# A change to a kernel

A Trainium2 kernel in Tile. Each change is traced through the code before it is run; then its result is given, and at the end why.

## The inputs

From the reference program:

~~~python
D_MODEL = 1024
BATCH = 1
SEQ = 512
DEPTH = 1
CHUNK = 64
MIX_WIDTH = D_MODEL
CONV_WIDTH = MIX_WIDTH // 2
CONV_HEADS = 8
CONV_K = 3
POOL_WIDTH = MIX_WIDTH - CONV_WIDTH
POOL_WINDOWS = (2, 4, 8, 16)
POOL_GROUPS = len(POOL_WINDOWS)
POOL_GW = POOL_WIDTH // POOL_GROUPS
IN_PROJ = 3 * CONV_WIDTH + POOL_WIDTH
N_GROUPS = 4
EXPERTS_PER_GROUP = 8
TOP_K_EXPERTS = 2
D_EXPERT = D_MODEL // 4
PLE_DIM = 256
LN_EPS = 1e-5
DEEPNORM_ALPHA = (2.0 * DEPTH) ** 0.25
DEEPNORM_BETA = (8.0 * DEPTH) ** -0.25
kernel_name = "hybrid_conv_pool_hmoe_deepnorm_block"
_drawn_inputs = setup_inputs
def setup_inputs(seed: int = 0) -> dict:
    key = jax.random.key(seed)
    ks = jax.random.split(key, 26)
    f32 = jnp.float32
    nrm = lambda k, shape, s: (jax.random.normal(k, shape, f32) * s)
    E = EXPERTS_PER_GROUP
    return {
        "x": nrm(ks[0], (BATCH, SEQ, D_MODEL), 1.0),
        "p": nrm(ks[1], (DEPTH, BATCH, SEQ, PLE_DIM), 1.0),
        "ln_in_g": 1.0 + nrm(ks[2], (D_MODEL,), 0.02),
        "ln_in_b": nrm(ks[3], (D_MODEL,), 0.02),
        "w_in": nrm(ks[4], (DEPTH, D_MODEL, IN_PROJ), D_MODEL ** -0.5),
        "conv_w": nrm(ks[5], (DEPTH, CONV_K, CONV_WIDTH), CONV_K ** -0.5),
        "conv_b": nrm(ks[6], (DEPTH, CONV_WIDTH), 0.02),
        "pool_w": nrm(ks[7], (DEPTH, POOL_GROUPS, POOL_GW, POOL_GW), POOL_GW ** -0.5),
        "pool_scale": 1.0 + nrm(ks[8], (DEPTH, POOL_WIDTH), 0.02),
        "w_out": nrm(ks[9], (DEPTH, MIX_WIDTH, D_MODEL), MIX_WIDTH ** -0.5 * DEEPNORM_BETA),
        "ln1_g": 1.0 + nrm(ks[10], (DEPTH, D_MODEL), 0.02),
        "ln1_b": nrm(ks[11], (DEPTH, D_MODEL), 0.02),
        "w_rg": nrm(ks[12], (DEPTH, D_MODEL, N_GROUPS), D_MODEL ** -0.5),
        "b_rg": nrm(ks[13], (DEPTH, N_GROUPS), 0.01),
        "w_re": nrm(ks[14], (DEPTH, N_GROUPS, D_MODEL, E), D_MODEL ** -0.5),
        "b_re": nrm(ks[15], (DEPTH, N_GROUPS, E), 0.01),
        "w_gate": nrm(ks[16], (DEPTH, N_GROUPS, E, D_MODEL, D_EXPERT), D_MODEL ** -0.5),
        "w_up": nrm(ks[17], (DEPTH, N_GROUPS, E, D_MODEL, D_EXPERT), D_MODEL ** -0.5),
        "w_down": nrm(ks[18], (DEPTH, N_GROUPS, E, D_EXPERT, D_MODEL), D_EXPERT ** -0.5 * DEEPNORM_BETA),
        "w_pg": nrm(ks[19], (DEPTH, D_MODEL, D_MODEL), D_MODEL ** -0.5),
        "b_pg": nrm(ks[20], (DEPTH, D_MODEL), 0.02),
        "w_ple": nrm(ks[21], (DEPTH, PLE_DIM, D_MODEL), PLE_DIM ** -0.5 * DEEPNORM_BETA),
        "ln2_g": 1.0 + nrm(ks[22], (DEPTH, D_MODEL), 0.02),
        "ln2_b": nrm(ks[23], (DEPTH, D_MODEL), 0.02),
    }
def setup_inputs(seed=0):
    import zlib
    import numpy as np
    out = dict(_drawn_inputs(seed))
    spreads = {}
    factors = {'conv_b': 5.587,
     'pool_scale': 6.178,
     'b_rg': 31.277,
     'b_re': 17.923,
     'b_pg': 29.514,
     'ln2_g': 8.036,
     'ln2_b': 8.24,
     'ln_in_b': 3.905}
    for name, (base, spread) in spreads.items():
        noise = np.random.default_rng([zlib.crc32(name.encode()), seed]).standard_normal(out[name].shape)
        drawn = base * np.exp(spread * noise) if base else spread * noise
        out[name] = __import__('jax').numpy.asarray(drawn.astype(out[name].dtype))
    for name, factor in factors.items():
        out[name] = (out[name] * factor).astype(out[name].dtype)
    return out
~~~

## The kernel

This version passes the check below. Parts that the changes do not touch are left out, as marked.

~~~python
import numpy as np
from contextlib import ExitStack
import concourse.bass as bass
import concourse.tile as tile
from concourse import mybir
from concourse.bass import ds
from concourse._compat import with_exitstack
F32 = mybir.dt.float32
F32R = mybir.dt.float32r
BF16 = mybir.dt.bfloat16
F16 = mybir.dt.float16
U32 = mybir.dt.uint32
I32 = mybir.dt.int32
AF = mybir.ActivationFunctionType
OP = mybir.AluOpType
AX = mybir.AxisListType
PSUM = bass.MemoryType.PSUM
DRAM = bass.MemoryType.DRAM
P = 128
T = 512
NC = T // P
D = 1024
KD = D // P
E = 32
EPG = 8
NG = 4
F = 256
CK = 3
WINDOWS = (2, 4, 8, 16)
ALPHA = 2.0 ** 0.25
EPS = 1e-5
NST = 4
SEQ = 'qhpqhpqpppp'
_Q = [tuple((18 + 4 * i + j, 32) for j in range(4)) for i in range(3)]
_H = [((4, 96), (30, 32)), ((5, 96), (31, 32))]
_P = [((6 + 2 * i, 64), (7 + 2 * i, 64)) for i in range(6)]
ORDER_S = [((0, 64), (1, 64)), ((2, 64), (3, 64))] + [{"q": _Q, "h": _H, "p": _P}[k].pop(0) for k in SEQ]
def _layout():
    slots, cap, g0 = [], {}, {}
    def slot(*lanes):
        s = len(slots)
        q, out = 0, []
        for r, w in lanes:
            cap[r], g0[r] = w, s * P + q
            while w:
                m = 64 if (w >= 64 and q % 64 == 0) else 32
                out.append((q, m, r))
                q += m
                w -= m
        slots.append(out)
    for lanes in ORDER_S:
        slot(*lanes)
    return slots, [cap[r] for r in range(E)], [g0[r] for r in range(E)]
SLOTS, CAP, G0 = _layout()
NS = len(SLOTS)
NOV = 8
# ... lines 57 to 64 left out
NPAR = _n
NPA = _c["lb"].stop
ROWS = ("ln_in_g", "ln_in_b", "ln1_g", "ln1_b", "ln2_g", "ln2_b", "b_pg")
BIG = 8192.0
# ... lines 69 to 83 left out
    key = np.array([2.0 ** 23 - 2.0 ** 16 * e if e < NST else 32 - e for e in range(E)])
# ... lines 85 to 113 left out
def block_kernel(ctx: ExitStack, tc: tile.TileContext, I, out):
    nc = tc.nc
    V, A, G, PE, SP = nc.vector, nc.scalar, nc.gpsimd, nc.tensor, nc.sync
    const = ctx.enter_context(tc.tile_pool(name="const", bufs=1))
    p1 = ctx.enter_context(tc.tile_pool(name="p1", bufs=1))
    small = ctx.enter_context(tc.tile_pool(name="small", bufs=1))
    ps = ctx.enter_context(tc.tile_pool(name="ps", bufs=1, space=PSUM))
    dram = ctx.enter_context(tc.tile_pool(name="dram", bufs=1, space=DRAM))
# ... lines 122 to 124 left out
    def pst(tag, nm="", shape=(P, 512), dt=F32):
        _pi[0] += 1
        banks[tag].append(banks[tag].pop(0))
        return ps.tile(list(shape), dt, tag=f"b{banks[tag][-1]}", name=f"{tag}{_pi[0]}_{nm}")
    def sm(nm, *shape, dt=F32, tag=None, bufs=1):
        return small.tile([P, *shape], dt, tag=tag or nm, bufs=bufs, name=nm)
    def s32(nm, *shape, dt=F32):
        return small.tile([E, *shape], dt, tag=nm, name=nm)
    def tmp(tag, bufs, shape, nm, dt=F32):
        return p1.tile(shape, dt, tag=tag, bufs=bufs, name=nm)
    par = const.tile([P, NPAR], F32, name="par")
    C = {k: par[:, v] for k, v in _c.items()}
    idn = C["ident"]
    tok = const.tile([P, NC, D], F32, name="tok")
    wrt = const.tile([P, KD, 40], F32, name="wrt")
    ob = const.tile([P, P], BF16, name="ob")
    ub = const.tile([P, P], BF16, name="ub")
    onr = const.tile([P, P], F32R, name="onr")
    onf = onr.bitcast(F32)
    eps_t = const.tile([P, 1], F32, name="eps_t")
    sgn = const.tile([P, 1], F32, name="sgn")
    h1d = dram.tile([1 + T, D], F32, name="h1d")
    SLOT = {}
    def mm3(o, lh, ll, rh, rl, start, stop):
        PE.matmul(o, lh, rh, start=start, stop=False)
        PE.matmul(o, lh, rl, start=False, stop=False)
        PE.matmul(o, ll, rh, start=False, stop=stop)
    stt_, mvt, rst, nmt = {}, {}, {}, {}
    def ln_part(key, src, h, n=2):
        if h == 0:
            stt_[key] = sm(f"st{key}", n, 6, tag=f"st{n}", bufs=4)
        V.bn_stats(stt_[key][:, h, :], src[:, h * (D // n):(h + 1) * (D // n)])
    def ln_var(key):
        mvt[key] = sm(f"mv{key}", 2, tag="mv", bufs=4)
        V.bn_aggr(mvt[key], stt_[key])
        rst[key] = sm(f"rs{key}", 1, tag="rs", bufs=4)
        A.activation(rst[key], mvt[key][:, 1:2], AF.Sqrt, bias=eps_t)
    def ln_rs(key):
        V.reciprocal(rst[key], rst[key])
    def ln_nm(key):
        nmt[key] = sm(f"nm{key}", 1, tag="nm", bufs=4)
        V.tensor_scalar(nmt[key], mvt[key][:, 0:1], rst[key], -1.0, OP.mult, OP.mult)
    raws, wsp = {}, {}
    def load_raw(n, parts=1):
        raws[n] = tmp(f"raw{n % 2}", 1, [P, 2, D], f"raw_{n}")
        if n < 8:
            src = I["win"][ORDER[n]]
        else:
            src = I["wout"][n - 8].rearrange("p (j k) n -> p j (k n)", j=2)
        for j in range(parts):
            js = slice(j * 2 // parts, (j + 1) * 2 // parts)
            SP.dma_start(raws[n][:, js, :], src[:, js, :])
# ... lines 177 to 198 left out
    ORDER = [4, 2, 0, 6, 7, 5, 3, 1]
# ... lines 200 to 218 left out
    SP.dma_start(wrt, I["wr"])
    G.memset(eps_t, EPS)
    G.memset(ob, 1.0)
    G.tensor_copy(onr, ob)
    warm = sm("warm", 1)
    A.activation(warm, eps_t, AF.Sqrt)
    wps = pst("u", "warm")
    for _ in range(WARM):
        PE.matmul(wps[:, 0:P], ob, ob, start=True, stop=True)
# ... lines 228 to 233 left out
    def norm0(c):
        if c < 2:
            lo, hi = tok[:, c, 0:512], tok[:, c, 512:D]
            A.activation(lo, lo, AF.Identity, bias=nmt[c], scale=rst[c])
            G.tensor_scalar(hi, hi, rst[c], nmt[c], OP.mult, OP.add)
        else:
            G.tensor_scalar(tok[:, c, :], tok[:, c, :], rst[c], nmt[c], OP.mult, OP.add)
    def tr0(half):
        hps[half] = [pst("t", f"h{half}") for _ in range(4)]
        for c in range(2):
            for k in range(KD):
                PE.transpose(hps[half][k // 2][:, (k % 2) * 256 + c * P:(k % 2) * 256 + (c + 1) * P],
                             tok[:, 2 * half + c, k * P:(k + 1) * P], idn)
    fulls = {}
    def full0(half, kk):
        fulls[half, kk] = tmp(("cv", "ct")[kk % 2], 2, [P, 2, 256], f"full{half}{kk}")
        for i in range(2):
            src, dst = hps[half][kk][:, i * 256:(i + 1) * 256], fulls[half, kk][:, i, :]
            g, b = C["lg"][:, 2 * kk + i:2 * kk + i + 1], C["lb"][:, 2 * kk + i:2 * kk + i + 1]
            if i == 0:
                A.activation(dst, src, AF.Identity, bias=b, scale=g)
            else:
                V.tensor_scalar(dst, src, g, b, OP.mult, OP.add)
    def split0(half, kk):
        sl = slice(half * 256, half * 256 + 256)
        A.copy(hTh2[kk][:, :, sl], fulls[half, kk])
        (G if kk % 2 else V).tensor_sub(hTl2[kk][:, :, sl], fulls[half, kk], hTh2[kk][:, :, sl].bitcast(F32))
    ups = {}
    def umm(n, j, half, ks):
        if (n, j) not in ups:
            ups[n, j] = pst("u", f"u{n}{j}")
        o = ups[n, j]
        ns = slice(0, 512) if half is None else slice(half * 256, half * 256 + 256)
        h, l = wsp[n]
        for k in ks:
            kn = slice(k * P, (k + 1) * P)
            mm3(o[:, ns], h[j][:, kn], l[j][:, kn], hTh[k][:, ns], hTl[k][:, ns], k == 0, k == KD - 1)
    ln_part(0, tok[:, 0, :], 0)
    ln_part(0, tok[:, 0, :], 1)
    ln_var(0)
    ln_rs(0)
    ln_nm(0)
    norm0(0)
    ln_part(1, tok[:, 1, :], 0)
    ln_part(1, tok[:, 1, :], 1)
    ln_var(1)
    ln_part(2, tok[:, 2, :], 0)
    ln_rs(1)
    ln_nm(1)
    norm0(1)
    ln_part(2, tok[:, 2, :], 1)
    ln_var(2)
    ln_rs(2)
    ln_nm(2)
    norm0(2)
# ... lines 289 to 296 left out
    split(0, (1,))
    ln_part(3, tok[:, 3, :], 0)
    ln_part(3, tok[:, 3, :], 1)
    ln_var(3)
    ln_rs(3)
    ln_nm(3)
    norm0(3)
# ... lines 304 to 323 left out
    def put_y(k, full):
        for i in range(2):
            f = full[:, i * 256:(i + 1) * 256]
            A.copy(yTh[i][:, k, :], f)
            V.tensor_sub(yTl[i][:, k, :], f, yTh[i][:, k, :].bitcast(F32))
    pm = {}
    def pool_a(g, u):
# ... lines 331 to 341 left out
        V.scalar_tensor_tensor(m, s[:, 16:], 1.0 / w, v[:, 16:], OP.mult, OP.subtract)
        hd = sm(f"hd{g}", 16, tag="hd", bufs=2)
        V.tensor_mul(hd[:, 0:w - 1], s[:, 16:16 + w - 1], C["rcnt"][:, 0:w - 1])
        V.tensor_sub(m[:, 0:w - 1], hd[:, 0:w - 1], v[:, 16:16 + w - 1])
        pm[g] = m
    def pool_b(g):
        o = pst("t", f"pw{g}")
        PE.matmul(o, poolw[:, g, :], pm[g], start=True, stop=True)
        fy.reverse()
        full = fy[0]
        V.tensor_scalar_mul(full, o, C["psc"][:, g:g + 1])
        put_y(4 + g, full)
# ... lines 354 to 377 left out
    def residual0():
        for j in range(2):
            A.mul(bc[:, j, :], bc[:, j, :], ALPHA)
        for c in range(NC):
            G.tensor_mul(tok[:, c, :], tok[:, c, :], bc[:, 0, :])
            G.tensor_add(tok[:, c, :], tok[:, c, :], bc[:, 1, :])
        bc1 = tmp("bc", 1, [P, 2, D], "bc1")
        for j in range(2):
            SP.dma_start(bc1[:, j, :], I["rows"][2 + j:3 + j].broadcast_to([P, D]))
        return bc1
    wrg, rbb = const.tile([P, KD, 40], F32, name="wrg"), const.tile([P, 40], F32, name="rbb")
    b1r = {}
    def router_prep(kk):
        for k in range(4 * kk, 4 * kk + 4):
            G.tensor_scalar(wrg[:, k, :], wrt[:, k, :], C["l1g"][:, k:k + 1], 0.0, OP.mult, OP.add)
        b1r[kk] = tmp("full", 2, [P, 4, 40], f"b1r{kk}")
        ks = slice(4 * kk, 4 * kk + 4)
        G.tensor_tensor(b1r[kk], wrt[:, ks, :], C["l1b"][:, ks].unsqueeze(2).broadcast_to([P, 4, 40]), OP.mult)
    def router_bias(kk):
        if kk == 0:
            b1r["p"] = pst("t", "rb")
        for k in range(4):
            PE.matmul(b1r["p"][:, 0:40], onf, b1r[kk][:, k, :], start=(kk + k == 0), stop=(kk == 1 and k == 3))
        if kk == 1:
            V.tensor_tensor(rbb, b1r["p"][:, 0:40], C["rb"], OP.add)
# ... lines 403 to 416 left out
    def ple_loads():
        ple["pT"] = [tmp(("vp", "pm")[k], 1, [P, T], f"pT{k}") for k in range(2)]
        for k in range(2):
            SP.dma_start(ple["pT"][k], I["pT"][:, k, :])
    def ple_loads2(j):
        ple["w", j] = tmp("sp", 2, [P, 2, 256], f"wple{j}")
        SP.dma_start(ple["w", j], I["wple"][j])
# ... lines 424 to 457 left out
    for s, lanes in enumerate(SLOTS):
        rs = list(dict.fromkeys(r for _, _, r in lanes))
        for j in range(3):
            if s == NS - 1 and j in HALVES:
                pieces += [("half", r, j) for r in rs] + [("rest", r, j) for r in rs]
            else:
                pieces += [("x", r, j) for r in rs]
        if s in PG_AFTER:
            pieces.append(("pg", 1 + PG_AFTER.index(s), 0))
    free = ["ra0"]
    keep = [0]
    W = {}
    regs = {}
    clk, ready = {"pe": 0.0, "dma": -2.0}, {}
    def pump(n=99, eng=SP):
        while pieces and n and len(free) + 90 * (pieces[0][0] == "rest") > keep[0]:
            n -= 1
            kind, r, j = pieces[0]
# ... lines 476 to 499 left out
    def done(*keys):
        for k in keys:
            tag = W.pop(k)[1]
            if tag == "bc" and len(pieces) < 26:
                bc2.append(tmp("bc", 1, [P, 2, D], "bc2"))
            elif k[0] == "x" and not ytags:
                ytags.append(tag)
            else:
                free.append(tag)
        pump()
    lrow = {}
    def last_load():
        for i, tag in enumerate(("vp", "pm", "sp", "sp")):
            lrow[i] = tmp(tag, 2 if tag == "sp" else 1, [1, 512], f"row2{i}")
            SP.dma_start(lrow[i], I["rows"][4 + i // 2:5 + i // 2, (i % 2) * 512:(i % 2) * 512 + 512])
    def last_rows():
        assert bc2
        for i in range(4):
            G.partition_broadcast(bc2[0][:, i // 2, (i % 2) * 512:(i % 2) * 512 + 512], lrow[i])
    h1T = tmp("h1T", 1, [P, KD, T], "h1T")
    korder = [0, 1, 4, 5, 6, 7, 2, 3]
    def wout(c, j, mid=None):
# ... lines 522 to 530 left out
        def add():
            V.tensor_add(tok[:, c, js], tok[:, c, js], o[:, 0:256])
            ln_part(f"1{c}", tok[:, c, :], j, 4)
        return add
    def ln1(c):
        key = f"1{c}"
        ln_var(key)
        ln_rs(key)
        for h in range(2):
            hs = slice(h * 512, (h + 1) * 512)
            V.tensor_scalar(tok[:, c, hs], tok[:, c, hs], mvt[key][:, 0:1], rst[key], OP.subtract, OP.mult)
    xnT = {}
    def tr1(c):
        for kk in range(2):
            pt = pst("t", f"tr{c}{kk}")
            for k in range(4):
                PE.transpose(pt[:, k * P:(k + 1) * P], tok[:, c, (4 * kk + k) * P:(4 * kk + k + 1) * P], idn)
            xnT[c, kk] = fy[kk].rearrange("p (k t) -> p k t", t=P)
            (A.copy if kk == 0 else V.tensor_copy)(xnT[c, kk], pt.rearrange("p (k t) -> p k t", t=P))
    def h1t(c):
        for k in range(KD):
            A.activation(h1T[:, k, c * P:(c + 1) * P], xnT[c, k // 4][:, k % 4, :], AF.Identity,
                         bias=C["l1b"][:, k:k + 1], scale=C["l1g"][:, k:k + 1])
    def affine1(c, eng=G):
        G.tensor_mul(tok[:, c, :], tok[:, c, :], bc1[:, 0, :])
        G.tensor_add(tok[:, c, :], tok[:, c, :], bc1[:, 1, :])
        eng.dma_start(h1d[1 + c * P:1 + (c + 1) * P, :], tok[:, c, :])
    def scale1(c):
        G.tensor_scalar(tok[:, c, :], tok[:, c, :], ALPHA, 0.0, OP.mult, OP.add)
    L = sm("L", NC, 40)
    mg, me = sm("mg", NC, 8), sm("me", NC, EPG)
    A12 = sm("A12", 2, NC, E)
    Ab = sm("Ab", NC, E, dt=BF16)
    rps = {}
    def router(c):
        rps[c] = pst("t", f"lg{c}")
        for k in range(KD):
            PE.matmul(rps[c][:, 0:40], xnT[c, k // 4][:, k % 4, :], wrg[:, k, :], start=(k == 0), stop=(k == KD - 1))
    def route(c):
        V.tensor_tensor(L[:, c, :], rps[c][:, 0:40], rbb, OP.add)
        ig, ie = sm("ig", 8, dt=U32), sm("ie", EPG, dt=U32)
        og, sel, es, oe = sm("og", NG), sm("sel", NG, EPG), sm("es", EPG), sm("oe", 2, EPG)
        V.max(mg[:, c, :], L[:, c, 0:8])
        V.max_index(ig, mg[:, c, :], L[:, c, 0:8])
# ... lines 575 to 587 left out
    def ple_unit(j, c):
        cs, js = slice(c * P, (c + 1) * P), slice(j * 256, (j + 1) * 256)
        st = {}
        def emb(k):
            if k == 0:
                st["z"] = pst("u" if j == 0 and c >= 2 else "q", f"pg{j}{c}")
                if c % 2 == 0:
                    sgp[j] = tmp("ct", 2, [P, 2, 256], f"sgp{j}{c}")
                st["s"] = sgp[j][:, c % 2, :]
            PE.matmul(st["z"][:, 256:512], ple["pT"][k][:, cs], ple["w", j][:, k, :], start=(k == 0), stop=(k == 1))
        def gate(k):
# ... lines 599 to 602 left out
            PE.matmul(g, onr[32 * (j // 2):32 * (j // 2) + 2, :], ple["b", j // 2][:, (j % 2) * 256:(j % 2 + 1) * 256],
                      start=False, stop=True)
            A.activation(st["s"], g, AF.Sigmoid)
            def add():
                V.tensor_mul(st["s"], st["z"][:, 256:512], st["s"])
                G.tensor_add(tok[:, c, js], tok[:, c, js], st["s"])
# ... lines 609 to 619 left out
    def there():
        if not quanta:
            return False
        j = quanta[0][0]
        return j == 0 or (("pg", j, 0) in W and max(ready["pg", j, 0], ready.get(("w", j), 0)) < clk["pe"])
    def fill(n):
        while n > 0 and quanta and (n > 500 or there()):
            quanta.pop(0)[1]()
            clk["pe"] += 0.43
            n -= 1
    def fill_until(*keys):
        t, n = max(ready[k] for k in keys), 0
        while there() and clk["pe"] + 0.43 * LEAN < t and n < MAXF:
            fill(1)
            n += 1
        clk["pe"] = max(clk["pe"], t)
# ... lines 636 to 712 left out
    PE.matmul(enp[:, 0:E], endr, roT, start=True, stop=True)
    ends = sm("ends", E)
    V.tensor_copy(ends, enp[:, 0:E])
    pos = pst("t", "pos")
# ... lines 717 to 722 left out
    def bcE(a):
        return a.unsqueeze(1).broadcast_to([P, NC, E])
    gp = sm("gp", NC, E)
    V.tensor_tensor(gp, pos3, bcE(ends), OP.is_ge)
    V.scalar_tensor_tensor(gp, gp, BIG, pos3, OP.mult, OP.add)
    gq = sm("gq", 2 * NC, E)
    def lists(gp, iotas, ns, nm, oq):
        V.tensor_tensor(gq.rearrange("p (i c) e -> p i c e", i=2), A12,
                        gp.unsqueeze(1).broadcast_to([P, 2, NC, E]), OP.mult)
        gi, si = sm("gi", 2 * NC, 1, dt=I32), sm("si", 2 * NC, 1, dt=I32)
        with nc.allow_low_precision(reason="whole numbers"):
            V.tensor_reduce(gi, gq, AX.X, OP.add)
# ... lines 735 to 737 left out
        V.tensor_tensor(oq, C["iota"][:, 0:P].unsqueeze(1).broadcast_to([P, 2 * NC, P]),
                        gi.broadcast_to([P, 2 * NC, P]), OP.is_equal)
        osl = sm("osl", 2 * NC, ns, dt=F16, tag="osl")
        V.tensor_tensor(osl, iotas.unsqueeze(1).broadcast_to([P, 2 * NC, ns]),
                        si.broadcast_to([P, 2 * NC, ns]), OP.is_equal)
        r = sm("r0", 2, NC, ns, dt=F16)
        V.tensor_tensor(r, osl.rearrange("p (i c) s -> p i c s", i=2),
                        C["tok1"].unsqueeze(1).unsqueeze(3).broadcast_to([P, 2, NC, ns]), OP.mult)
        tp = pst("t", f"tab{nm}")
        for a in range(2 * NC):
            PE.matmul(tp[:, 0:ns], oq[:, a, :], r[:, a // NC, a % NC, :], start=(a == 0), stop=(a == 2 * NC - 1))
        idx, tkf = sm("idx" + nm, ns, dt=I32), sm("tkf" + nm, ns)
        V.tensor_copy(idx, tp[:, 0:ns])
        V.tensor_scalar(tkf, tp[:, 0:ns], -1.0, None, OP.add)
        return oq, osl, idx, tkf
    def slot_weights(oq, osl, ns, nm, ob_):
# ... lines 754 to 756 left out
        for j in range(3):
            r3 = sm(f"r3{j}", 2 * NC, ns, dt=BF16, tag=f"r{(j + 1) % 3}")
            V.tensor_tensor(r3, osl, wparts[j].rearrange("p i c -> p (i c)").unsqueeze(2).broadcast_to(
                [P, 2 * NC, ns]), OP.mult)
            for a in range(2 * NC):
                PE.matmul(tp[:, 0:ns], ob_[:, a, :], r3[:, a, :], start=(j == 0 and a == 0),
                          stop=(j == 2 and a == 2 * NC - 1))
        wsl = sm("wsl" + nm, ns)
        V.tensor_copy(wsl, tp[:, 0:ns])
        return wsl
    xgs, xTs, gps, ohs, acts, aTs, ys = {}, {}, {}, {}, {}, {}, {}
    def gather(s, idx, i, dst=None):
        xgs[s] = tmp(f"x{s % 2}", 1, [P, D], f"xg{s}") if dst is None else dst
        clk["dma"] += 1.46
        G.indirect_dma_start(out=xgs[s], out_offset=None, in_=h1d,
                             in_offset=bass.IndirectOffsetOnAxis(ap=idx[:, i:i + 1], axis=0),
                             bounds_check=T, oob_is_err=False)
    def xtr(s, dst=None):
        xTs[s] = tmp("x2", 1, [P, KD, P], f"xT{s}") if dst is None else dst
        for kk in range(2):
            pt = pst("t", f"xt{s}{kk}")
            for k in range(4):
                PE.transpose(pt[:, k * P:(k + 1) * P], xgs[s][:, (4 * kk + k) * P:(4 * kk + k + 1) * P], idn)
            A.copy(xTs[s][:, 4 * kk:4 * kk + 4, :], pt.rearrange("p (k t) -> p k t", t=P))
    def gate_up(s, lanes, kh, mid=None):
        if kh == 0:
            gps[s] = pst("g", f"gu{s}")
        g = gps[s]
        for k in range(4 * kh, 4 * kh + 4):
            if mid and k % 4 == 2:
                mid()
            for q, m, r in lanes:
                PE.matmul(g[q:q + m, :], xTs[s][:, k, q:q + m],
                          W["x", r, kh][0][:, (k % 4) * 512:(k % 4 + 1) * 512],
                          start=(k == 0), stop=(k == KD - 1), tile_position=(0, q))
        clk["pe"] += 3.45
        done(*[("x", r, kh) for r in dict.fromkeys(r for _, _, r in lanes)])
    def act(s, wsl, tkf, i, oh=None):
        g = gps[s]
        sa = tmp("ct", 2, [P, 2, F], f"sa{s}")
        A.activation(sa[:, 0, :], g[:, 0:F], AF.Sigmoid)
        if s == NS - 1:
            A.activation(warm, eps_t, AF.Sqrt)
        V.tensor_mul(sa[:, 0, :], g[:, 0:F], sa[:, 0, :])
        V.scalar_tensor_tensor(sa[:, 1, :], g[:, F:2 * F], wsl[:, i:i + 1], sa[:, 0, :], OP.mult, OP.mult)
        acts[s] = sa
        if s == NS - 1:
            return
        ohs[s] = tmp("cv", 2, [P, T], f"oh{s}", F32R) if oh is None else oh
        V.tensor_scalar(ohs[s], C["iota"], tkf[:, i:i + 1], None, OP.is_equal)
    def atr(s):
        pt = pst("t", f"at{s}")
        for c in range(2):
            PE.transpose(pt[:, c * P:(c + 1) * P], acts[s][:, 1, c * P:(c + 1) * P], idn)
        aTs[s] = tmp("full", 2, [P, 2, P], f"aT{s}")
        A.copy(aTs[s], pt[:, 0:2 * P].rearrange("p (c t) -> p c t", t=P))
    def down(s, lanes, y2=None):
        if s == NS - 1:
            y2 = ys[s] = tmp("x2", 1, [P, 2, 512], f"y{s}")
        else:
            y2 = tmp(ytags[0], 1, [P, 2, D], f"y{s}", F32R) if y2 is None else y2
            yh, yl = y2[:, 0, :], y2[:, 1, :]
        yp = [pst("u", f"y{s}{h}") for h in range(2)]
        for c, h in ((0, 0), (0, 1), (1, 0), (1, 1)) if s == NS - 1 else ((0, 0), (1, 0), (0, 1), (1, 1)):
            hs = slice(h * 512, (h + 1) * 512)
            for q, m, r in lanes:
                PE.matmul(yp[h][q:q + m, :], aTs[s][:, c, q:q + m],
                          W["x", r, 2][0][:, c * D + h * 512:c * D + (h + 1) * 512],
                          start=(c == 0), stop=(c == 1), tile_position=(0, q))
            if c == 0:
                continue
            if s == NS - 1:
                A.copy(y2[:, h, :], yp[h])
                continue
            A.copy(yh[:, hs], yp[h])
            V.tensor_sub(yl[:, hs], yp[h], yh[:, hs].bitcast(F32))
            ys[s] = (yh, yl)
        clk["pe"] += 3.6
        done(*[("x", r, 2) for r in dict.fromkeys(r for _, _, r in lanes)])
    def scatter(s, cs=range(NC), mid=None, hs=(0, 1)):
        yh, yl = ys[s]
        for c in cs:
            for h in hs:
                if mid and h:
                    mid()
                w = slice(h * 512, (h + 1) * 512)
                o = pst("u", f"sc{s}{c}{h}")
                PE.matmul(o, ohs[s][:, c * P:(c + 1) * P], yh[:, w], start=True, stop=False)
                PE.matmul(o, ohs[s][:, c * P:(c + 1) * P], yl[:, w], start=False, stop=True)
                V.tensor_add(tok[:, c, w], tok[:, c, w], o)
            clk["pe"] += 0.88
    eid = s32("eid", 1, dt=I32)
    G.tensor_copy(eid, ef)
    A.copy(warm[0:E, :], ef)
    pump(99, A)
    regs["eid"] = eid
    pump(PUMPS[2])
    oq, osl, idx, tkf = lists(gp, C["iota"][:, 0:NS], NS, "m", oqm)
    gather(0, idx, 0)
    gather(1, idx, 1)
    pump()
    scale1(2)
    scale1(3)
    gx, wt, dd, dn = sm("gx", NC, NG), sm("wt", 2, NC), sm("dd", NC, 1), sm("dn", NC, 1)
    gsum = sm("gsum", NC, 1)
    V.tensor_tensor(gx, L[:, :, 0:NG], mg[:, :, 0:1].broadcast_to([P, NC, NG]), OP.subtract)
    V.tensor_tensor(dd, me[:, :, 1:2], me[:, :, 0:1], OP.subtract)
    A.activation(gx, gx, AF.Exp)
    A.activation(dd, dd, AF.Exp)
    V.tensor_reduce(gsum, gx, AX.X, OP.add)
    V.reciprocal(gsum, gsum)
    V.tensor_scalar(dn, dd, 1.0, None, OP.add)
    V.reciprocal(dn, dn)
    V.tensor_tensor(dn, dn, gsum, OP.mult)
    V.tensor_copy(wt[:, 0, :].unsqueeze(2), dn)
    V.tensor_tensor(wt[:, 1, :].unsqueeze(2), dd, dn, OP.mult)
    wparts = [sm(f"wp{j}", 2, NC, dt=BF16) for j in range(3)]
    for j in range(3):
        V.tensor_copy(wparts[j], wt)
        if j < 2:
            V.tensor_tensor(wt, wt, wparts[j], OP.subtract)
    fill(FILL[5])
    xtr(0)
    wsl = slot_weights(oq, osl, NS, "m", oqb)
    for add in hold[1:]:
        add()
    hold.clear()
    free.append("mx")
    pump()
    gate_up(0, SLOTS[0], 0)
    fill(len(quanta) - 3 * 10 * NC)
    gate_up(0, SLOTS[0], 1)
    ov, ui, u = s32("ov", 1), s32("ui", 1, dt=I32), s32("u", 1, dt=BF16)
    nov_t = small.tile([1, 1], I32, tag="nov", name="nov")
    def units():
        capp, capb = pst("t", "cap"), s32("capb", 1, dt=BF16)
        V.tensor_copy(capb, C["capcol"][0:E, :])
        PE.matmul(capp[0:E, 0:1], roT, capb, start=True, stop=True)
        V.tensor_tensor(ov, cnt, capp[0:E, 0:1], OP.subtract)
        V.tensor_scalar(ui, ov, 0.0, 31.0, OP.max, OP.add)
        V.tensor_scalar(ui, ui, 5, None, OP.arith_shift_right)
        V.tensor_copy(u, ui)
    def units_sum():
        nvp = pst("t", "nov")
        PE.matmul(nvp[0:1, 0:1], u, ob[0:E, 0:1], start=True, stop=True)
        V.tensor_copy(nov_t, nvp[0:1, 0:1])
    def overflow():
        nov = nc.values_load(nov_t[0:1, 0:1], min_val=0, max_val=E)
        with tc.If(nov > 0):
            ocp, orp, eop = pst("t", "offc"), pst("t", "offr"), pst("u", "eov")
            scr = tmp("h1T", 1, [P, 2048 + 4 * E], "scr")
            oho = tmp("rw", 1, [P, T], "oho", F32R)
            y2o = tmp(free.pop(0), 1, [P, 2, D], "y2o", F32R)
            fa, fb = scr[:, 0:512], scr[0:E, 512:640].bitcast(BF16)
            base, go = fa[:, 0:E], fa[:, P:P + NC * E].rearrange("p (c e) -> p c e", e=E)
            ur, om, om2 = fb[:, 0:P], fb[:, P:P + E], fb[:, P + E:P + 2 * E]
            off, offe = s32("off", 1), s32("offe", 1)
            PE.matmul(ocp[0:E, 0:1], ub[0:E, 0:E], u, start=True, stop=True)
            V.tensor_copy(off, ocp[0:E, 0:1])
            V.tensor_tensor(offe, off, u, OP.add)
            V.tensor_scalar(om, C["iota"][0:E, 0:E], off, None, OP.is_ge)
            V.tensor_scalar(om2, C["iota"][0:E, 0:E], offe, None, OP.is_lt)
            V.tensor_tensor(om, om, om2, OP.mult)
            V.tensor_copy(ur, C["ecol"][0:E, :].broadcast_to([E, P]))
            PE.matmul(eop[:, 0:E], ur, om, start=True, stop=True)
            wf, wi = scr[:, 2048:2048 + E], scr[:, 2048 + E:].bitcast(I32)
            V.tensor_scalar(wf, eop[:, 0:E], 3.0 * P, C["tok1"][:, 0:1], OP.mult, OP.add)
            for i in range(3):
                V.tensor_scalar(wi[:, i * E:(i + 1) * E], wf, i * P - 1.0, None, OP.add)
            V.tensor_copy(ur, u.broadcast_to([E, P]))
            PE.matmul(orp[:, 0:E], ur, ub[0:E, 0:E], start=True, stop=True)
            V.scalar_tensor_tensor(base, orp[:, 0:E], 32.0, ends, OP.mult, OP.subtract)
            V.tensor_scalar(go, gp, BIG, 2.0 * BIG, OP.is_lt, OP.mult)
            V.tensor_tensor(go, go, gp, OP.add)
            V.tensor_tensor(go, go, bcE(base), OP.add)
            V.tensor_scalar(go, go, -BIG, None, OP.add)
            oqo, oslo, idxo, tkfo = lists(go, C["iota"][:, 0:NOV], NOV, "o", scr[:, 1024:1536].bitcast(F16))
            wslo = slot_weights(oqo, oslo, NOV, "o", scr[:, 1536:2048].bitcast(BF16))
            def quad(j):
                s = NS + j
                lanes = [(32 * l, 32, ("v", j, l)) for l in range(4)]
                def load(i):
                    for l in range(4):
                        tag = free.pop(0)
                        w = tmp(tag, 1, [P, 2048], f"w_v{j}{l}_{i}")
                        k = i * E + 4 * j + l
                        G.indirect_dma_start(out=w, out_offset=None, in_=I["wx"].rearrange("e i p n -> (e i p) n"),
                                             in_offset=bass.IndirectOffsetOnAxis(ap=wi[:, k:k + 1], axis=0),
                                             bounds_check=3 * E * P - 1, oob_is_err=False)
                        W["x", ("v", j, l), i] = (w, tag)
                gather(s, idxo, j, tmp(f"x{(NS - 2) % 2}", 1, [P, D], f"xg{s}"))
                xtr(s, scr[:, 0:D].rearrange("p (k t) -> p k t", t=P))
                for kh in range(2):
                    load(kh)
                    gate_up(s, lanes, kh)
                act(s, wslo, tkfo, j, oho)
                atr(s)
                load(2)
                down(s, lanes, y2o)
                scatter(s)
                V.tensor_scalar(sel["over"], token_row("ct", 2), tkfo[:, j:j + 1], None, OP.is_equal)
                take("over", ys[s])
                if j + 1 < NOV:
                    with tc.If(nov > 4 * (j + 1)):
                        quad(j + 1)
            quad(0)
    tsp, sel, zr = {}, {}, []
    def split_tok(c, eng):
        hs, ls = tsp["h"][:, c, :], tsp["l", c // 2][:, c % 2, :]
        A.copy(hs, tok[:, c, :])
        eng.tensor_sub(ls, tok[:, c, :], hs.bitcast(F32))
        tsp[c] = (hs, ls)
    def token_row(*tag):
        t = tmp(*tag, [P, P], "tkc")
        V.tensor_copy(t, tkf[:, NS - 1:NS].broadcast_to([P, P]))
        pt = pst("t", "tkr")[:, 0:P]
        PE.transpose(pt, t, idn)
        return pt
    def selectors():
        s = NS - 1
        pt = token_row("rw", 1)
        sr = tmp(free.pop(0), 1, [P, NC + 4, P], "sel", F32R)
        for c in range(NC):
            sel[c] = sr[:, c, :]
            V.tensor_scalar(sel[c], pt, 1.0, C["tok1"][:, c:c + 1], OP.add, OP.is_equal)
        for i, k in enumerate((s - 2, s - 1, "own")):
            sel[k] = sr[:, NC + i, :]
            V.tensor_scalar(sel[k], pt, tkf[:, (s - 2 + i):(s - 1 + i)], None, OP.is_equal)
        sel["over"] = sr[:, NC + 3, :]
        sf = sel["own"] = sel["own"].bitcast(F32)
        dn_, to = sm("drop", 2), sm("to", 1, dt=I32)
        drop, neg = dn_[:, 0:1], dn_[:, 1:2]
        tu = tmp("ct", 2, [P, P], "tu")
        V.tensor_tensor(tu, sf, C["utri"], OP.mult)
        V.tensor_reduce(drop, tu, AX.X, OP.add)
        V.tensor_scalar(neg, tkf[:, s:s + 1], 0.0, None, OP.is_lt)
        V.tensor_tensor(drop, drop, neg, OP.add)
        V.tensor_scalar(drop, drop, 1.0, BIG, OP.min, OP.mult)
        V.tensor_tensor(to, drop, tkf[:, s:s + 1], OP.add)
        sel["to"] = to
    def take(key, rows, start=False):
        for h in range(2):
            for i in range(2):
                PE.matmul(zr[h], sel[key], rows[i][:, h * 512:(h + 1) * 512], start=start and i == 0, stop=False)
    def take_own(h):
        PE.matmul(zr[h], sel["own"], ys[NS - 1][:, h, :], start=False, stop=True)
    def ln_dve(c):
        for h in range(2):
            ln_part(f"2{c}", tok[:, c, :], h)
        ln_var(f"2{c}")
        nmt[f"2{c}"] = None
    def ln_act(c):
        key = f"2{c}"
        st = sm(f"acc{c}", 8, tag="acc")
        acc, nm, e = st[:, 0:4], st[:, 4:7], st[:, 7:8]
        r = rst[key] = sm(f"rs{key}", 1, tag="rs", bufs=4)
        def part(func, i, h, **kw):
            d = tmp("ct", 2, [P, 512], f"d{c}{i}{h}")
            A.activation(d, tok[:, c, h * 512:h * 512 + 512], func, accum_out=acc[:, 2 * i + h:2 * i + h + 1], **kw)
        part(AF.Identity, 0, 0)
        A.activation(nm[:, 0:1], acc[:, 0:1], AF.Identity, scale=-1.0 / D)
        part(AF.Identity, 0, 1)
        A.activation(nm[:, 1:2], acc[:, 1:2], AF.Identity, scale=-1.0 / D, bias=nm[:, 0:1])
        part(AF.Square, 1, 0, bias=nm[:, 1:2])
        A.activation(e, acc[:, 2:3], AF.Identity, scale=1.0 / D, bias=eps_t)
        part(AF.Square, 1, 1, bias=nm[:, 1:2])
        A.activation(r, acc[:, 3:4], AF.Sqrt, scale=1.0 / D, bias=e)
        nmt[key] = nm
    def ln_pool(c, lo, hi):
        key = f"2{c}"
        if nmt[key] is None:
            ln_nm(key)
            nm = nmt[key]
        else:
            A.activation(nmt[key][:, 2:3], nmt[key][:, 1:2], AF.Identity, scale=rst[key])
            nm = nmt[key][:, 2:3]
        for a in range(lo, hi, 512):
            b = min(a + 512, hi)
            t = tok[:, c, a:b]
            A.activation(t, t, AF.Identity, bias=nm, scale=rst[key])
            G.tensor_mul(t, t, bc2[0][:, 0, a:b])
        t = tok[:, c, lo:hi]
        G.tensor_add(t, t, bc2[0][:, 1, lo:hi])
    def affine_a(c, lo=0, hi=D):
        t, own = tok[:, c, lo:hi], f"2{c}" in mvt
        V.scalar_tensor_tensor(t, t, mvt[f"2{c}"][:, 0:1] if own else nmt[f"2{c}"][:, 1:2], bc2[0][:, 0, lo:hi],
                               OP.subtract if own else OP.add, OP.mult)
    def affine_b(c, lo=0, hi=D):
        t = tok[:, c, lo:hi]
        V.scalar_tensor_tensor(t, t, rst[f"2{c}"], bc2[0][:, 1, lo:hi], OP.mult, OP.add)
    def store(c, lo=0, hi=D):
        SP.dma_start(out[c * P:(c + 1) * P, lo:hi], tok[:, c, lo:hi])
    def last_slot(lanes):
        s = NS - 1
        p = s - 1
        gate_up(s, lanes, 0, lambda: scatter(p, (0, 1)))
        ln_act(0)
        ln_dve(1)
        scatter(p, (2,))
        gate_up(s, lanes, 1)
        ln_rs("20")
        ln_rs("21")
        A.activation(warm, eps_t, AF.Sigmoid)
        ln_pool(0, 0, D)
        store(0)
        act(s, wsl, tkf, s)
        ln_pool(1, 0, D)
        store(1)
        scatter(p, (3,))
        take(p, ys[p])
        atr(s)
        ln_act(2)
        ln_dve(3)
        ln_rs("23")
        affine_a(3)
        affine_b(3)
        store(3)
        ln_rs("22")
        affine_a(2)
        affine_b(2)
        store(2)
        down(s, lanes)
        for h in range(2):
            take_own(h)
        key = "2r"
        stt_[key] = sm("st2r", 2, 6, tag="st2", bufs=4)
        for h in range(2):
            V.bn_stats(stt_[key][:, h, :], zr[h])
        ln_var(key)
        row = tmp("x0", 1, [P, D], "row")
        for h in range(2):
            t = row[:, h * 512:(h + 1) * 512]
            V.scalar_tensor_tensor(t, zr[h], mvt[key][:, 0:1], bc2[0][:, 0, h * 512:(h + 1) * 512], OP.subtract, OP.mult)
        ln_rs(key)
        V.scalar_tensor_tensor(row, row, rst[key], bc2[0][:, 1, :], OP.mult, OP.add)
        G.indirect_dma_start(out=out, out_offset=bass.IndirectOffsetOnAxis(ap=sel["to"][:, 0:1], axis=0),
                             in_=row, in_offset=None, bounds_check=T - 1, oob_is_err=False)
    clk["pe"] = 8.0
    for s in range(NS):
        lanes = SLOTS[s]
        rs = list(dict.fromkeys(r for _, _, r in lanes))
        end = s == NS - 1
        if s in KEEP:
            keep[0] = KEEP[s]
        if s == NS - 3:
            selectors()
            keep[0] = 2
            last_load()
        if s == NS - 2:
            fill(999)
            zr.extend(pst("q", f"zr{h}") for h in range(2))
            for c in range(NC):
                take(c, tsp[c], c == 0)
            free += [tsp["tag", i] for i in range(2)]
            keep[0] = 99
            overflow()
            keep[0] = 0
            last_rows()
        if end:
            assert not pieces
            keep[0] = 0
            last_slot(lanes)
            break
        if s:
            fill_until(*[("x", r, 0) for r in rs])
            gate_up(s, lanes, 0)
            if s == NS - 3:
                gather(s + 2, idx, s + 2)
            scatter(s - 1, (0, 1))
            if s == NS - 3:
                tsp["h"] = tmp("h1T", 1, [P, NC, D], "tokh", F32R)
                for i in range(2):
                    tsp["tag", i] = free.pop(0)
                    tsp["l", i] = tmp(tsp["tag", i], 1, [P, 2, D], f"tokl{i}", F32R)
                split_tok(0, G)
                split_tok(1, V)
                keep[0] = 3
            fill_until(*[("x", r, 1) for r in rs])
            gate_up(s, lanes, 1)
        act(s, wsl, tkf, s)
        if s + 3 < NS:
            gather(s + 2, idx, s + 2)
        xtr(s + 1)
        if s:
            scatter(s - 1, (2,))
        else:
            fill(FILL0)
        atr(s)
        clk["pe"] += 1.2
        if s:
            scatter(s - 1, (3,), lambda: fill(MIDF))
        if s == NS - 3:
            split_tok(2, G)
            split_tok(3, G)
        if s == NS - 2:
            take(s - 1, ys[s - 1])
        fill(FILLS[s])
        if s == 1:
            units()
        if s == 2:
            units_sum()
        fill_until(*[("x", r, 2) for r in rs])
        down(s, lanes)
KEEP = {NS - 4: 3}
MIDF = 4
WLAG = 2.0
HALVES = (0, 1, 2)
PG_AFTER = (2, 4, 6)
WARM = 56
PUMPS = (4, 2, 1)
FILL = (7, 4, 7, 0, 10, 12)
FILL0 = 4
FILLS = [2] * 13
LEAN = 1.0
MAXF = 10
def kernel(**inputs):
    import concourse.bacc as _bacc
    from concourse.bass_utils import run_bass_kernel_spmd as _run
    nc = _bacc.Bacc("TRN2", target_bir_lowering=False, num_devices=1)
    arrays = {k + "_in": np.ascontiguousarray(v) for k, v in _host(inputs).items()}
    I = {k[:-3]: nc.dram_tensor(k, v.shape, mybir.dt.from_np(v.dtype), kind="ExternalInput").ap()
         for k, v in arrays.items()}
    out = nc.dram_tensor("out_dram", (T, D), F32, kind="ExternalOutput").ap()
    with tile.TileContext(nc) as tc:
        block_kernel(tc, I, out)
    r = _run(nc, [arrays], core_ids=[0])
    return r.results[0]["out_dram"].reshape(1, T, D)
~~~

## The check

Each version is built for the chip and then run in the instruction-level simulator with its race detector on. The run must end, and the outputs must be finite and agree with the reference within bounds. A version can fail by a data race, a semaphore race, a deadlock, NaN or inf, wrong values, a read of memory that it has not written, or a refusal by the build. The simulator fills memory that was never written with NaN and refuses most reads of bytes that still belong to an earlier tile. Tile gives a tile its slot at its first write; tiles of one tag take their slots in the order in which the code first writes them, while other ready work may be reordered; a deadlock over slots is found when the kernel is built.

## Change 1, to the kernel above

~~~diff
--- before.py
+++ after.py
@@ -1001,10 +1001,16 @@
     def take_own(h):
         PE.matmul(zr[h], sel["own"], ys[NS - 1][:, h, :], start=False, stop=True)
     def ln_dve(c):
+        key = f"2{c}"
         for h in range(2):
-            ln_part(f"2{c}", tok[:, c, :], h)
-        ln_var(f"2{c}")
-        nmt[f"2{c}"] = None
+            ln_part(key, tok[:, c, :], h)
+        mvt[key] = sm(f"mv{key}", 2, tag="mv", bufs=4)
+        V.bn_aggr(mvt[key], stt_[key])
+        nmt[key] = None
+    def ln_sqrt(c):
+        key = f"2{c}"
+        rst[key] = sm(f"rs{key}", 1, tag="rs", bufs=4)
+        A.activation(rst[key], mvt[key][:, 1:2], AF.Sqrt, bias=eps_t)
     def ln_act(c):
         key = f"2{c}"
         st = sm(f"acc{c}", 8, tag="acc")
@@ -1049,33 +1055,38 @@
     def last_slot(lanes):
         s = NS - 1
         p = s - 1
+        A.activation(warm, eps_t, AF.Sqrt)
         gate_up(s, lanes, 0, lambda: scatter(p, (0, 1)))
         ln_act(0)
         ln_dve(1)
+        ln_sqrt(1)
         scatter(p, (2,))
         gate_up(s, lanes, 1)
         ln_rs("20")
         ln_rs("21")
-        A.activation(warm, eps_t, AF.Sigmoid)
         ln_pool(0, 0, D)
         store(0)
+        A.activation(warm, eps_t, AF.Sigmoid)
+        ln_dve(2)
         act(s, wsl, tkf, s)
-        ln_pool(1, 0, D)
+        ln_sqrt(2)
+        affine_a(1)
+        ln_rs("22")
+        affine_b(1)
         store(1)
         scatter(p, (3,))
         take(p, ys[p])
         atr(s)
-        ln_act(2)
+        ln_pool(2, 0, D)
+        store(2)
         ln_dve(3)
+        ln_sqrt(3)
+        affine_a(3)
         ln_rs("23")
-        affine_a(3)
         affine_b(3)
         store(3)
-        ln_rs("22")
-        affine_a(2)
-        affine_b(2)
-        store(2)
         down(s, lanes)
+        take(p - 1, ys[p - 1])
         for h in range(2):
             take_own(h)
         key = "2r"
@@ -1099,8 +1110,6 @@
         if s in KEEP:
             keep[0] = KEEP[s]
         if s == NS - 3:
-            selectors()
-            keep[0] = 2
             last_load()
         if s == NS - 2:
             fill(999)
@@ -1148,14 +1157,15 @@
         if s == NS - 3:
             split_tok(2, G)
             split_tok(3, G)
-        if s == NS - 2:
-            take(s - 1, ys[s - 1])
         fill(FILLS[s])
         if s == 1:
             units()
         if s == 2:
             units_sum()
         fill_until(*[("x", r, 2) for r in rs])
+        if s == NS - 4:
+            selectors()
+            keep[0] = 2
         down(s, lanes)
 KEEP = {NS - 4: 3}
 MIDF = 4
~~~

### Trace

1. The diff, in its order.
- `ln_dve` loses the Sqrt. It allocates `mvt[key]` (tag "mv", bufs 4), runs `bn_aggr`, and sets `nmt[key] = None`.
- New `ln_sqrt` allocates `rst[key]` (tag "rs", bufs 4) and does the Sqrt on ScalarE.
- `last_slot` start: an added Sqrt on `warm`, and `ln_sqrt(1)`.
- `last_slot` middle: the Sigmoid warm-up moves after `store(0)`. `ln_dve(2)` comes before `act`, with `ln_sqrt(2)` after it. Chunk 1 goes to `affine_a/affine_b`.
- `last_slot` tail: `ln_act(2)` goes, chunk 2 goes to `ln_pool`, and chunk 3 to `ln_dve`, `ln_sqrt`, `affine_a`, `ln_rs`, `affine_b`.
- After `down(s, lanes)`: new `take(p - 1, ys[p - 1])`, on the two `zr` PSUM tiles and a y tile.
- Main loop: `selectors()` and `keep[0] = 2` move from the start of trip NS-3 to just before `down` in trip NS-4. They touch, among others, tags "rw", "ct", a "t" bank and one tag popped from `free`.
- Main loop, trip NS-2: `take(s - 1, ys[s - 1])` is removed.

2. Numbers. `ORDER_S` has 2 pairs plus 11 letters of `SEQ`, so NS = 13. The last slot is s = 12, p = 11, p - 1 = 10. Trips NS-4, NS-3, NS-2 are 9, 10, 11.

3. Statistics names. Does each reader find its writer? Chunk 1: `ln_dve(1)` writes `mvt["21"]`, `ln_sqrt(1)` writes `rst["21"]`, `ln_rs("21")` inverts it. Then `affine_a(1)` finds "21" in `mvt` and uses subtract, and `affine_b(1)` uses the inverted `rst`. Chunk 2: `ln_dve(2)`, `ln_sqrt(2)`, `ln_rs("22")`, then `ln_pool(2, 0, D)` sees `nmt` None and calls `ln_nm`, which multiplies mean, rst and -1. Chunk 3: `ln_sqrt(3)`, `ln_rs("23")`, `affine_b(3)`. Chunk 0 still has `ln_act(0)`, then `ln_rs("20")`. All names are written first.

4. Is chunk 2 complete when `ln_dve(2)` reads it? `scatter(p, (2,))` is called before `gate_up(s, lanes, 1)`, so its `V.tensor_add` on `tok[:, 2, :]` precedes in program order and Tile tracks the RAW dependency. Chunk 3's `scatter(p, (3,))` likewise precedes `ln_dve(3)`.

5. Small tags. Tag "rs" gets "20", "21", "22", "23", "2r": five tiles over four buffers. "2r" needs "20" released, whose last reader is in `ln_pool(0, 0, D)`, far earlier. Tag "mv" gets "21", "22", "23", "2r" after tiles whose readers were finished in `ln1`. No closed loop there.

6. ScalarE tables. `warm` is rewritten with Sqrt, then Sigmoid, then Sqrt inside `act` when `s == NS - 1`. The Trainium skill states that the compiler puts a table load ahead of any activation that needs one, so these placements matter for time only.

7. `selectors()` in trip 9. Is a tag available for `free.pop(0)`? `KEEP = {NS - 4: 3}` sets `keep[0]` to 3 at the start of trip 9. `gate_up(9, lanes, 0)` and `gate_up(9, lanes, 1)` return tags through `done`. The printed condition `len(free) + 90 * (...) > keep[0]` stops whole-piece loads at 3; the body of `pump` is left out. One pop leaves about two, and `keep[0] = 2` then guards the two pops for `tsp["tag", i]` in trip 10. Its inputs, among them `tkf[:, 10..12]` and `C["tok1"]`, are ready since `lists`. `tu` on tag "ct" displaces older `sa` tiles, and `sa9` was read by `atr(9)` before the call. Nothing visible blocks it.

8. The selector key. In `selectors`, s = 12, so keys s - 2 = 10 and s - 1 = 11 are set. `take(10, ...)` finds `sel[10]`, and its flags are start False, stop False. `zr` is opened by `take(c, tsp[c], c == 0)` in trip 11 and closed by `take_own`. Moving one addend within that group leaves the sum algebraically intact.

9. The y tile that `take(10, ys[10])` reads. `down` has `y2 = tmp(ytags[0], 1, [P, 2, D], f"y{s}", F32R)`, then `yh, yl = y2[:, 0, :], y2[:, 1, :]` and `ys[s] = (yh, yl)`. One tag and one buffer serve y0 to y11. Does `ytags` hold another tag by turns? The only printed change to it is `elif k[0] == "x" and not ytags: ytags.append(tag)`, which adds only when empty, and `down` always reads element 0 without popping. The line creating the list is left out; no printed line rotates it.

10. Slot life under the old order. y10 is written in `down(10)`. Trip 11 reads it in `scatter(10, (0, 1))`, `(2,)`, `(3,)` and `take(10, ...)`, all ahead of `down(11)`, which first writes y11 by `A.copy(yh[:, hs], yp[h])`. So y10 is released before y11 needs the slot.

11. Slot life under the new order. The readers of y10 now include `take(p - 1, ys[p - 1])` after `down(12)`. y11 gets its slot at its first write in `down(11)`, and that slot is y10's single buffer, freed only after all accessors of y10, that late `take` among them. Can the late `take` run before y11 exists? Its matmuls write `zr[h]`, the same PSUM regions already written by `take(p, ys[p])`, which comes earlier in `last_slot`. Tile keeps write-after-write order on those regions, so the late take follows `take(11, ys[11])`, and that reads y11.

12. The cycle in full: y11's first write waits for the release of y10. The release of y10 waits for `take(10, ...)`. That waits for `take(11, ...)` on `zr`, which waits for y11's write. No spare slot breaks it, as bufs is 1. Last slot's own y12 uses "x2", so it gives no relief.

13. Does the overflow branch change this? `take("over", ys[s])` uses `y2o` on its own popped tag, so it leaves y10 and y11 alone. Nor would a stale read of y11 bytes come first, since the allocator holds y11 back rather than handing over a slot with readers pending.

14. Weighing. The LayerNorm rearrangement and the earlier `selectors()` close on the printed lines. The delayed `take` keeps y10 alive past the write and use of y11 in a one-buffer tag, and the dependency on `zr` rules out any reordering that would escape. This is met on every schedule, and slot deadlocks are found while building. The residual doubt is the left-out definition of `ytags`. The forecast is a deadlock over the y slot at build time.

Verdict before the run: it deadlocks (chance of passing: 5 in 100).

### Result

The version deadlocked.

~~~text
DeadlockException: Deadlock detected!
Tile y11_5314 (needed by I-5321, InstTensorCopy from kernel.py::831) is waiting for a slot of tag 'raw0' of pool 'p1' (bufs=1); all of that tag's slots are held by y10_3712.
If the tiles on a line above must be live at the same time, raise bufs= for their tag or give some of them another tag.
  line 1190, in kernel: with tile.TileContext(nc) as tc:
~~~

## Trying a fix

Steps 11 and 12 found this: `y11_5314` wants `raw0`, whose single slot `y10_3712` holds for the late `take(p - 1, ys[p - 1])`. A repair must separate y11 from y10. `overflow()` pops a tag for `y2o` and never returns it, so y11 can inherit that tag.

~~~diff
--- before.py
+++ after.py
@@ -907,5 +907,6 @@
             scr = tmp("h1T", 1, [P, 2048 + 4 * E], "scr")
             oho = tmp("rw", 1, [P, T], "oho", F32R)
-            y2o = tmp(free.pop(0), 1, [P, 2, D], "y2o", F32R)
+            ytags.insert(0, free.pop(0))
+            y2o = tmp(ytags[0], 1, [P, 2, D], "y2o", F32R)
             fa, fb = scr[:, 0:512], scr[0:E, 512:640].bitcast(BF16)
             base, go = fa[:, 0:E], fa[:, P:P + NC * E].rearrange("p (c e) -> p c e", e=E)
~~~

`down(11)` now reads the new `ytags[0]`, while y10 keeps `raw0` to the end. The shape and the number of pops are unchanged, so no space is added. Every use of `y2o` lies in the conditional block, traced before y11. The remaining risk is a left-out use of `ytags`, or a second fault from the early `selectors()` that the deadlock hid. Both look small, so a pass is likely. Chance of passing: 86 in 100.

The patched version passed the check.

The pass confirms that y10 and y11 no longer wait on each other, with the late take and the early `selectors()` both kept; the patched version was not run on a chip. The patch cures the fault and gives up no part of the change. It makes y11's first write wait for the uses of `y2o` in the conditional block, so those cannot overlap. The run does not show that the overflow branch was taken, and it does not test each hunk alone.

## Why change 1 failed

The deciding rule is Tile's: a slot is handed on only when the tile holding it has no accessor left. Before the change, `take(s - 1, ys[s - 1])` in trip 11 came ahead of `down(11)`, so every reader of y10 preceded y11's first write, and one buffer was enough. With the read moved behind `down(12)`, both tiles have to be live at once.

On a chip. The build stops while the instructions are being ordered, so no program exists and nothing reaches a chip.

The trace in hindsight. Step 12 decided it, resting on the single buffer of step 9 and the `zr` order of step 11, and the message bears it out. Step 9 left open whether `ytags` rotates, since the line creating it is left out; the message settles that both tiles shared one tag. Step 7 left the slot supply for the earlier `selectors()` partly to the unprinted body of `pump`; the patched version keeps that move, so it builds. The LayerNorm rearrangement of steps 3 to 6 is also kept in the patched version and passes with it.

To carry over. When a read of a tile is moved later, list the next tile of the same tag and its buffer count: if the moved read now follows, through a shared accumulator or otherwise, something that needs the next tile, a one-buffer tag cannot be ordered. With n buffers the same test applies to the first tile after it that finds all of that tag's slots held by tiles with accessors left.
